# A change to a kernel

A Trainium2 kernel in raw Bass. Each change is traced through the code before it is run; then its result is given, and at the end why.

## The inputs

From the reference program:

~~~python
D_MODEL = 1024
BATCH = 1
SEQ = 2048
DEPTH = 1
CHUNK = 64
RET_HEADS = 4
RET_DK = 128
RET_DV = 128
GDN_HEADS = 4
GDN_DK = 128
GDN_DV = 128
CONV_WIDTH = 4
D_FF = 4 * D_MODEL
ROPE_BASE = 10000.0
NORM_EPS = 1e-6
RET_QK_W = RET_HEADS * RET_DK
RET_W = RET_HEADS * RET_DV
GDN_QK_W = GDN_HEADS * GDN_DK
GDN_W = GDN_HEADS * GDN_DV
MIX_W = RET_W + GDN_W
CONV_CH = 2 * GDN_QK_W + GDN_W
D_IN = 2 * RET_QK_W + 2 * RET_W + 2 * GDN_QK_W + 2 * GDN_W + 2 * GDN_HEADS
N_MOD = 6
kernel_name = "hybrid_retention_gdn_adaln_block"
_drawn_inputs = setup_inputs
def setup_inputs(seed: int = 0) -> dict:
    key = jax.random.key(seed)
    ks = jax.random.split(key, 20)
    f32 = jnp.float32
    nrm = lambda k, shape, s: jax.random.normal(k, shape, f32) * s
    dt = jnp.exp(jax.random.uniform(ks[7], (DEPTH, GDN_HEADS), f32, np.log(1e-3), np.log(1e-1)))
    return {
        "x": nrm(ks[0], (BATCH, SEQ, D_MODEL), 1.0),
        "c": nrm(ks[1], (BATCH, D_MODEL), 1.0),
        "ada_w": nrm(ks[2], (DEPTH, D_MODEL, N_MOD * D_MODEL), 0.5 * D_MODEL ** -0.5),
        "ada_b": nrm(ks[3], (DEPTH, N_MOD * D_MODEL), 0.02),
        "norm_mix_w": 1.0 + nrm(ks[4], (DEPTH, D_MODEL), 0.02),
        "w_in": nrm(ks[5], (DEPTH, D_MODEL, D_IN), D_MODEL ** -0.5),
        "conv_w": nrm(ks[6], (DEPTH, CONV_WIDTH, CONV_CH), CONV_WIDTH ** -0.5),
        "a_log": jnp.log(jax.random.uniform(ks[8], (DEPTH, GDN_HEADS), f32, 1.0, 16.0)),
        "dt_bias": dt + jnp.log(-jnp.expm1(-dt)),
        "ret_norm_w": 1.0 + nrm(ks[9], (DEPTH, RET_W), 0.02),
        "gdn_norm_w": 1.0 + nrm(ks[10], (DEPTH, GDN_DV), 0.02),
        "w_out": nrm(ks[11], (DEPTH, MIX_W, D_MODEL), MIX_W ** -0.5),
        "norm_mlp_w": 1.0 + nrm(ks[12], (DEPTH, D_MODEL), 0.02),
        "w_ff1": nrm(ks[13], (DEPTH, D_MODEL, D_FF), D_MODEL ** -0.5),
        "w_ff2": nrm(ks[14], (DEPTH, D_FF, D_MODEL), D_FF ** -0.5),
        "norm_final_w": 1.0 + nrm(ks[15], (D_MODEL,), 0.02),
    }
def setup_inputs(seed=0):
    import zlib
    import numpy as np
    out = dict(_drawn_inputs(seed))
    spreads = {}
    factors = {'norm_mix_w': 8.0,
     'a_log': 2.884,
     'ret_norm_w': 28.47,
     'gdn_norm_w': 27.304,
     'norm_mlp_w': 21.592,
     'norm_final_w': 7.884}
    for name, (base, spread) in spreads.items():
        noise = np.random.default_rng([zlib.crc32(name.encode()), seed]).standard_normal(out[name].shape)
        drawn = base * np.exp(spread * noise) if base else spread * noise
        out[name] = __import__('jax').numpy.asarray(drawn.astype(out[name].dtype))
    for name, factor in factors.items():
        out[name] = (out[name] * factor).astype(out[name].dtype)
    return out
~~~

## The kernel

This version passes the check below. Parts that the changes do not touch are left out, as marked.

~~~python
from contextlib import ExitStack
import numpy as np
import concourse.bass as bass
from concourse import mybir
ACT = mybir.ActivationFunctionType
ALU = mybir.AluOpType
AX = mybir.AxisListType
F32 = mybir.dt.float32
F32R = mybir.dt.float32r
P = 128
D = 1024
SEQ = 2048
NT = 512
NB = SEQ // NT
KT = D // P
HEADS = 4
UNITS = NB * HEADS
SUB = NT // P
CHUNK = 64
FF = 4 * D
# ... lines 21 to 23 left out
HIST = TAPS - 1
UNIT = 8
GK, GQ, GV, RK, RQ, RV, RG, GZ = range(UNIT)
FFG = 4
NG = FF // P // FFG
NRAW = 2
HALVES = 4
LEVELS = 7
SLOTS = 64
# ... lines 33 to 37 left out
PROJ, OUT, FF1, FF2 = range(4)
def dense_plan():
    def proj(n, i):
        return (PROJ, n, i, 0)
    def ff(b, g):
        return [(FF1, b, g, i) for i in range(FFG)], [(FF2, b, g, i) for i in range(FFG)]
    tiles = [proj(0, i) for i in range(UNIT)]
    slots = []
    for n in range(UNITS + 1):
        b, u = n // HEADS, n % HEADS
        p = [proj(n + 1, i) for i in range(UNIT)]
        if b == 0:
            new, per = p, [1] * SLOTS
        elif n == UNITS:
            new = [(OUT, b - 1, j, 0) for j in range(KT)]
            one, two = zip(*[ff(b - 1, g) for g in range(NG)])
            new += list(one[0]) + list(one[1])
# ... lines 55 to 61 stand in the diff
            new = p[0:4] + o + p[4:8] + one + two
            per = [3] * SLOTS
        elif u < HEADS - 1:
            new = []
            for g in (2 * u - 1, 2 * u):
                one, two = ff(b - 1, g)
                at = 0 if g % 2 else 4
                new += [p[at]] + one[0:2] + [p[at + 1]] + one[2:4] + [p[at + 2]] + two[0:2] + [p[at + 3]] + two[2:4]
            per = [3] * SLOTS
        else:
            (a5, c5), (a6, c6), (a7, c7) = (ff(b - 1, g) for g in (5, 6, 7))
            if n + 1 < UNITS:
                new = (a5[0:3] + p[0:1] + a5[3:4] + p[1:2] + c5[0:2] + p[2:3] + c5[2:4] + a6[0:1] + a6[1:4] + p[3:4]
                       + c6[0:2] + p[4:5] + c6[2:3] + c6[3:4] + a7[0:2] + p[5:6] + a7[2:4] + p[6:7] + c7[0:1]
# ... lines 76 to 83 stand in the diff
    return tiles, slots
TILES, WINDOWS = dense_plan()
TILE_AT = {t: g for g, t in enumerate(TILES)}
def steps(n, s):
    first, per = WINDOWS[n]
    at = first + sum(per[:s])
    return range(at, at + per[s])
def weight_index(tile):
    kind, b, x, y = tile
    if kind == PROJ:
        return b % HEADS * UNIT + x
    if kind == OUT:
        return HEADS * UNIT + x
    return HEADS * UNIT + KT + 2 * FFG * x + (FFG if kind == FF2 else 0) + y
GROUP_OF, TAKEN = [], []
for _tile in TILES:
    GROUP_OF.append(len(TAKEN))
    _kind, _b, _x, _y = _tile
    if _kind == PROJ:
        TAKEN.append(("proj_evac", UNIT * _b + _x + 1))
    elif _kind == OUT:
        TAKEN.append(("out_evac", KT * _b + _x + 1))
    elif _kind == FF1:
        TAKEN.append(("ff1_evac", NG * FFG * _b + FFG * _x + _y + 1))
# ... lines 108 to 114 stand in the diff
KEPT = {x: i + 1 for i, x in enumerate(x for x in NORMS[1:] if x[0] != "m")}
RING_AT = {}
for _b in range(NB):
    if _b + 1 < NB:
        for _kind in ("sq", "xn"):
            for _j in range(KT):
                RING_AT[_kind, _b + 1, _j] = len(RING_AT)
    for _j in range(2 * HEADS - 1):
        RING_AT["mix", _b, _j] = len(RING_AT)
RING_USES = sorted(RING_AT, key=RING_AT.get)
def ring_free(at):
    kind, b, j = RING_USES[at]
# ... lines 127 to 151 left out
def build(nc, xT, w_all, w_gate, ada_w, c_col, ada_b, norms, par, masks, cos, sin, gate_par, out):
    ctx = ExitStack()
    with ctx:
        def sb(name, shape, dt=F32):
            return ctx.enter_context(nc.sbuf_tensor(name, shape, dt))
        S = {n: ctx.enter_context(nc.semaphore(n)) for n in SEMAPHORES}
        mixed_kept = nc.dram_tensor("mixed_kept", (NB, 2 * HEADS, P, NT), F32, kind="Internal").ap()
        hT = sb("hT", [P, 2, KT, NT], F32R)
        mT = sb("mT", [P, 2, KT, NT], F32R)
        w2 = sb("w2", [P, 2, HALVES, 4 * P], F32R)
        raw = sb("raw", [P, NRAW, KT * P])
        x1 = sb("x1", [P, KT, NT])
        hid = sb("hid", [P, 2, FFG, NT], F32R)
# ... lines 165 to 173 stand in the diff
        T, U, X, Lm, bD = yk, yv, sqk, sqq, gs
        kdec, smask, ymix = th, swp, th
        conv_at = {GK: yk, GQ: LT, GV: orr}
        tanh_at = {GK: th, GQ: sqk, GV: sqq}
        pg = sb("pg", [P, 3, HIST + NT])
        pr = sb("pr", [P, 5, NT])
        gts = sb("gts", [P, 2, NT])
        rot = sb("rot", [P, 2, NT])
        vret = sb("vret", [P, NT])[:, :]
        io = sb("io", [P, 4, NT])
        row1 = sb("row1", [P, NT])
        cs = sb("cs", [P, 2, NT])
# ... lines 186 to 198 left out
        A1, B1, GA, A2, B2, GM, WF = (ab[:, 48 + i * KT:48 + (i + 1) * KT] for i in range(7))
# ... lines 200 to 214 left out
        acc = ctx.enter_context(nc.psum_tensor("acc", [P, 2, 512], F32))
        pm = ctx.enter_context(nc.psum_tensor("pm", [P, 6, 512], F32))
        bA, bB, bC, bD_, bE, bF = (pm[:, i, :] for i in range(6))
# ... lines 218 to 237 left out
        gateT = io[:, 3, :]
# ... lines 239 to 244 left out
        def ada_slot(k):
            at = 4 * ada_at[k]
            return mixing[:, at:at + 4, :].rearrange("p a n -> p (a n)")
        ada_acc = [x.rearrange("p a n -> p (a n)") for x in (io[:, :, :], x1[:, 0:4, :], x1[:, 4:8, :])]
        def used(tile):
# ... lines 250 to 255 stand in the diff
        @block.sync
        def _(e):
            e.dma_start(ab[:, 104:112], c_col).then_inc(S["mod_par_in"], 16)
            e.dma_start(ab[:, 112:160], ada_b).then_inc(S["mod_par_in"], 16)
# ... lines 260 to 267 left out
            for k in range(3 * KT):
# ... lines 269 to 272 left out
                if k == 3:
                    load(0)
                    load(1)
                    e.dma_start(x1[:, :, :], xT[0]).then_inc(S["x1_in"], 16)
                    e.dma_start(lmask[:, :, :], masks[:, 4:4 + LEVELS, :]).then_inc(S["lmask_in"], 16)
# ... lines 278 to 285 left out
        def _(e):
            def dense(d):
                g, k = divmod(d, KT)
                kind, b, i, y = TILES[g]
# ... lines 290 to 294 left out
                group = GROUP_OF[g]
                if kind == FF2:
# ... lines 297 to 299 left out
                    name, count = TAKEN[group - 2]
                    e.wait_ge(S[name], count)
                if kind == PROJ:
                    x = hT[:, :, k, :]
# ... lines 304 to 310 stand in the diff
                        e.wait_ge(S["mix_l"], 2 * (b + 1))
                elif kind == FF1:
                    x = mT[:, :, k, :]
                    if i == 0 and y == 0:
                        e.wait_ge(S["h_lo"], KT * SPLIT["m", b] + k + 1)
                else:
                    x = hidden(b, i)[:, :, k % 4, :]
                    if y == 0 and half == 0:
                        e.wait_ge(S["hid_lo"], NG * FFG * b + FFG * i + k + 1)
                bank = acc[:, group % 2, :]
                slot = local % HALVES
                at = k % 4
# ... lines 323 to 327 left out
                if k % 4 == 3:
                    m.then_inc(S["w_used"], 1)
# ... lines 330 to 337 left out
            def gate_rows(b, bank):
                e.wait_ge(S["h_lo"], KT * (SPLIT["h", b] + 1))
# ... lines 340 to 355 left out
            def mix(n, s):
# ... lines 357 to 365 left out
                if s == 9:
# ... lines 367 to 373 left out
                    turn(bD_, pr[:, RV - RK, :]).then_inc(S["rt_out"], 1)
# ... lines 375 to 390 left out
                if s == 16:
# ... lines 392 to 395 left out
                    four(bD_, smask, vret).then_inc(S["r_upd"], 1)
# ... lines 397 to 409 left out
                if 22 <= s <= 42 and s % 4 == 2:
                    l = (s - 22) // 4 + 1
                    e.wait_ge(S["lvl_mask"], (LEVELS - 1) * n + l)
                    if l == 1:
                        e.wait_ge(S["t_ready"], n + 1)
                    else:
                        e.wait_ge(S["t_next"], (LEVELS - 2) * n + l - 1)
                        turn(bF, T).then_inc(S["t_turned"], 1)
                    four(bE, Lm, T).then_inc(S["x_out"], 1)
                if 24 <= s <= 44 and s % 4 == 0:
                    l = (s - 24) // 4 + 1
                    e.wait_ge(S["x_ready"], (LEVELS - 1) * n + l)
                    if l > 1:
                        e.wait_ge(S["u_turned"], (LEVELS - 2) * n + l - 1)
# ... lines 424 to 426 left out
                    if l < LEVELS - 1:
                        four(bB, U, X).then_inc(S["y_out"], 1)
                    else:
                        four(bF, X, U).then_inc(S["y_out"], 1)
# ... lines 431 to 433 left out
                if s in range(46, 62, 4):
                    t = (s - 46) // 4
                    if t == 0:
                        e.wait_ge(S["u_next"], n + 1)
# ... lines 438 to 444 left out
                if s in range(49, 65, 4):
                    t = (s - 49) // 4
                    e.wait_ge(S["vnew_ready"], SUB * n + t + 1)
                    if t == 0:
                        e.wait_ge(S["kd_ready"], n + 1)
                        e.wait_ge(S["ro_steps"], 6 * n + 6)
                        if u == 0 and n:
                            e.wait_ge(S["xn_ready"], KT * (SPLIT["m", n // HEADS - 1] + 1))
                        if u == 3 and n + 1 < UNITS:
                            e.wait_ge(S["gate_steps"], GSTEPS * (n // HEADS + 1) + 2)
                    e.matmul(sub(bD_, t), sub(knat, t), rv_[:, 1, :], start=True, stop=True).then_inc(S["upd_out"], 1)
                    e.matmul(sub(bA, t), sub(attn, t), rv_[:, 1, :], start=True, stop=True).then_inc(S["o2_out"], 1)
            def turned_out(n):
                e.wait_ge(S["go_steps"], 6 * n + 6)
                turn(bE, og).then_inc(S["go_t"], 1)
# ... lines 460 to 480 left out
            for n in range(UNITS + 1):
                b, u = n // HEADS, n % HEADS
                for s in range(SLOTS):
                    for d in steps(n, s):
                        dense(d)
# ... lines 486 to 494 stand in the diff
                    if u == 0 and b >= 1:
                        if s == 34:
                            if n < UNITS:
                                e.wait_ge(S["ro_steps"], 6 * n + 2)
                            column_sums(NORM["m", b - 1], bD_)
                        if s == 36:
                            row_everywhere(NORM["m", b - 1], bD_)
                    if u == 2 and b + 1 < NB:
                        if s == 40:
                            e.wait_ge(S["mix_r"], n + 1)
                            column_sums(NORM["h", b + 1], bC)
# ... lines 506 to 516 left out
        def _(e):
            def hi(local):
                tile = local // 2
                e.wait_ge(RAWSEM[tile % NRAW], 16 * (tile // NRAW + 1))
                if local >= HALVES:
                    e.wait_ge(S["w_used"], local - HALVES + 1)
                e.activation(w2[:, 0, local % HALVES, :], raw[:, tile % NRAW, local % 2 * NT:(local % 2 + 1) * NT],
                             ACT.Copy).then_inc(S["w_hi"], 1)
            def square(n, j, x):
                kind, b = NORMS[n]
                if j == 0 and n:
                    e.wait_ge(S["colsum_ready"], n)
                    before, at = NORMS[n - 1]
                    if before == "f":
                        e.wait_ge(S["o_ready"], KT * (at + 1))
                    else:
                        e.wait_ge(S["xn_ready"], KT * (SPLIT[before, at] + 1))
                if j == 1 and n and NORMS[n - 1][0] == "f":
                    for q in OSEM:
                        e.wait_ge(q, 32 * (NORMS[n - 1][1] + 1))
                if j >= 3:
                    e.wait_ge(S["sq_added"], (KT - 1) * n + j - 2)
                dst = sqrow if j == 0 else io[:, j % 2, :]
                e.activation(dst, x, ACT.Square).then_inc(S["sq_ready"], 1)
            def modulated(hn, dst, A, B, j):
# ... lines 542 to 547 left out
                e.activation(dst[:, 0, j, :], io[:, 2 + j % 2, :], ACT.Copy).then_inc(S["h_hi"], 1)
            def next_h(b, j):
                if j == 0:
                    e.wait_ge(S["w_used"], used((PROJ, HEADS * b - 1, UNIT - 1, 0)))
                modulated(SPLIT["h", b], hT, A1, B1, j)
            def h_for_mlp(b, j):
                if j == 0:
                    e.wait_ge(S["w_used"], used((OUT, b, KT - 1, 0)))
# ... lines 556 to 560 left out
            def evac(g):
                _, n, i, _ = TILES[g]
                e.wait_ge(S["w_used"], 2 * g + 2)
# ... lines 564 to 573 left out
                dst = pg[:, i, HIST:HIST + NT] if i < 3 else pr[:, i - 3, :]
                e.activation(dst, acc[:, GROUP_OF[g] % 2, :], ACT.Copy).then_inc(S["proj_evac"], 1)
            def hidden_high(b, g, i):
                f = NG * FFG * b + FFG * g + i
                if i == 0 and b == NB - 1 and g % 2:
                    e.wait_ge(S["mix_l"], 2 * NB)
                if i == 0 and b == NB - 1 and g >= 2:
                    e.wait_ge(S["w_used"], used((FF2, b, g - 2, FFG - 1)))
                elif i == 0 and b == NB - 1 and g == 0:
                    e.wait_ge(S["w_used"], used((FF2, b - 1, NG - 1, FFG - 1)))
                elif i == 0 and b < NB - 1 and (b or g):
                    e.wait_ge(S["w_used"], used((FF2, b, g - 1, FFG - 1) if g else (FF2, b - 1, NG - 1, FFG - 1)))
                e.wait_ge(S["ff1_evac"], f + 1)
                e.activation(hidden(b, g)[:, 0, i, :], ffs[:, i % 2, :], ACT.Copy).then_inc(S["hid_hi"], 1)
            def dense(d):
                g, k = divmod(d, KT)
                kind, b, i, y = TILES[g]
# ... lines 591 to 594 left out
                if k == KT - 1 and kind == PROJ:
                    evac(g)
                if k == KT - 1 and kind == FF1:
                    f = NG * FFG * b + FFG * i + y
                    e.wait_ge(S["w_used"], 2 * g + 2)
                    e.wait_ge(S["ff1_evac"], f)
# ... lines 601 to 611 stand in the diff
                if at >= RING:
                    name, count = ring_free(at - RING)
                    e.wait_ge(S[name], count)
                sem, _, dst = ring_in(key)
                if kind == "mix":
                    n = HEADS * b + j % HEADS
                    if j < HEADS:
                        e.wait_ge(S["mr_kept"], 16 * (n + 1))
                    else:
                        e.wait_ge(S["mg_kept"], 16 * ((HEADS - 1) * b + j - HEADS + 1))
                    e.dma_start(dst, mixed_kept[b, j]).then_inc(sem, 16)
# ... lines 623 to 633 stand in the diff
                    e.wait_ge(S["rot_q"], m)
                    e.wait_ge(S["r_upd"], m)
                    e.activation(swp[0:64, :], pr[64:128, 0, :], ACT.Copy).then_inc(S["swap_k"], 1)
                    e.activation(swp[64:128, :], pr[0:64, 0, :], ACT.Copy).then_inc(S["swap_k"], 1)
                if s == 44:
                    e.wait_ge(S["conv_steps"], 12 * m + 4)
                    e.activation(tanh_at[GV], conv_at[GV], ACT.Tanh, scale=0.5).then_inc(S["tanh_v"], 1)
                if s == 47:
                    e.wait_ge(S["proj_evac"], UNIT * m + RQ + 1)
                    e.wait_ge(S["rot_k"], m + 1)
                    e.activation(swp[0:64, :], pr[64:128, 1, :], ACT.Copy).then_inc(S["swap_q"], 1)
                    e.activation(swp[64:128, :], pr[0:64, 1, :], ACT.Copy).then_inc(S["swap_q"], 1)
                if s == 48:
                    e.wait_ge(S["conv_steps"], 12 * m + 8)
                    e.wait_ge(S["y_out"], (LEVELS - 1) * m)
                    e.activation(tanh_at[GQ], conv_at[GQ], ACT.Tanh, scale=0.5).then_inc(S["tanh_q"], 1)
                if s == 53:
                    e.wait_ge(S["conv_steps"], 12 * m + 12)
                    e.wait_ge(S["mr_kept"], 16 * m)
                    e.activation(tanh_at[GK], conv_at[GK], ACT.Tanh, scale=0.5).then_inc(S["tanh_k"], 1)
            def mix(n, s):
# ... lines 655 to 660 left out
                if s == 9:
                    e.wait_ge(S["rt_out"], n + 1)
                    e.wait_ge(S["y_k"], n + 1)
                    e.activation(kdec, bC, ACT.Copy, scale=par_col(n, C_KDEC)).then_inc(S["kdec_r"], 1)
                    e.activation(vret, bD_, ACT.Copy).then_inc(S["v_r"], 1)
                if s == 10 and n and u:
                    e.wait_ge(S["mix_g"], n)
                    e.dma_start(mixed_kept[n // HEADS, HEADS + u - 1], og).then_inc(S["mg_kept"], 16)
                if s == 12:
# ... lines 670 to 672 left out
                    e.activation(vnat, bB, ACT.Copy, scale=0.5).then_inc(S["v_nat"], 1)
# ... lines 674 to 676 left out
                if s == 15:
                    e.wait_ge(S["kt_out"], n + 1)
                    e.activation(kT, bE, ACT.Copy).then_inc(S["kt_ready"], 1)
                if s == 20:
                    e.wait_ge(S["t_first_out"], n + 1)
                    e.activation(T, bE, ACT.Copy).then_inc(S["t_ready"], 1)
                if 22 <= s <= 42 and s % 4 == 2:
                    l = (s - 22) // 4 + 1
                    if l > 1:
                        e.wait_ge(S["y_out"], (LEVELS - 1) * n + l - 1)
                        e.wait_ge(S["t_turned"], (LEVELS - 2) * n + l - 1)
                        e.activation(U, bF, ACT.Copy).then_inc(S["u_turned"], 1)
                    e.wait_ge(S["x_out"], (LEVELS - 1) * n + l)
                    e.activation(X, bE, ACT.Copy).then_inc(S["x_ready"], 1)
# ... lines 691 to 693 left out
                if s == 38:
                    e.wait_ge(S["mix_r"], n + 1)
                    e.dma_start(mixed_kept[n // HEADS, u], ymix).then_inc(S["mr_kept"], 16)
# ... lines 697 to 703 left out
            def gdn_square(m):
                e.wait_ge(S["go_steps"], 6 * m + 2)
                e.activation(Dm, og, ACT.Square).then_inc(S["gsq"], 1)
# ... lines 707 to 710 left out
            e.activation(wgs[:, 0, :, :], wg[:, :, :], ACT.Copy).then_inc(S["wg_split"], 1)
# ... lines 712 to 727 left out
            e.dma_start(x1[:, :, :], xT[0]).then_inc(S["x1_in"], 16)
            for s in range(SLOTS):
                front(0, s)
            for n in range(UNITS + 1):
                b, u = n // HEADS, n % HEADS
                for s in range(SLOTS):
                    for d in steps(n, s):
                        dense(d)
                    if s == 1 and n:
                        gdn_square(n - 1)
                    if n < UNITS:
# ... lines 739 to 752 stand in the diff
                    if u == 2 and b + 1 < NB:
                        if s == 0:
                            for j in range(RING):
                                ring_load("sq", b + 1, j)
                        if 10 <= s < 10 + 3 * KT and (s - 10) % 3 == 0:
                            j = (s - 10) // 3
                            sem, count, x = ring_in(("sq", b + 1, j))
                            e.wait_ge(sem, count)
                            square(NORM["h", b + 1], j, x)
# ... lines 762 to 795 left out
            for j in range(KT):
                e.wait_ge(S["o_ready"], KT * (NB - 1) + j + 1)
                e.dma_start(out[NB - 1, :, j, :], io[:, j % 4, :]).then_inc(OSEM[j % 4], 16)
            for q in OSEM:
                e.wait_ge(q, 32 * NB)
        @block.vector
        def _(e):
            one = 1.0
            def scaled_sums(n, bank):
                e.wait_ge(S["colsum_ready"], n + 1)
                e.tensor_scalar(ms, bank[:, 0:2 * SUB:2], 1.0 / D, EPS, ALU.mult, ALU.add).then_inc(S["ms_ready"], 1)
# ... lines 807 to 809 left out
            def add_square(n, j):
                e.wait_ge(S["sq_ready"], KT * n + j + 1)
                if j > 1:
                    e.wait_ge(S["sq_added"], (KT - 1) * n + j - 1)
                e.tensor_tensor(sqrow, sqrow, io[:, j % 2, :], ALU.add).then_inc(S["sq_added"], 1)
            def normed(hn, row, j, x):
                if j >= 2:
                    e.wait_ge(S["hf_ready"], KT * hn + j - 1)
                e.tensor_tensor(io[:, j % 2, :], x, row, ALU.mult).then_inc(S["xn_ready"], 1)
            def next_normed(b, j):
                if j == 0:
                    e.wait_ge(S["row_kept"], KEPT["h", b])
                sem, count, x = ring_in(("xn", b, j))
                e.wait_ge(sem, count)
                normed(SPLIT["h", b], row1[:, :], j, x)
            def keep_row(n, bank):
                e.wait_ge(S["row_ready"], n + 1)
                e.tensor_copy(row1[:, :], bank).then_inc(S["row_kept"], 1)
            def out_tile(b, j):
                if j == 0:
# ... lines 830 to 836 stand in the diff
            def gates_copy(m, bank):
                e.wait_ge(S["gate_rows"], m + 1)
                e.tensor_scalar(gateT[0:8, :], bank[0:8, :], one, None, ALU.mult).then_inc(S["gate_copied"], 1)
            def gates(m, k, bank):
# ... lines 841 to 882 left out
            def conv(m, order, i, taps):
                y = conv_at[i]
                cw = para[:, m % HEADS, TAPS * i:TAPS * i + TAPS]
                for j in taps:
                    if j == 0:
                        e.tensor_scalar(y, pg[:, i, 0:NT], cw[:, 0:1], None, ALU.mult).then_inc(S["conv_steps"], 1)
                    else:
                        e.wait_ge(S["conv_steps"], 12 * m + TAPS * order + j)
                        e.scalar_tensor_tensor(out=y, in0=pg[:, i, j:j + NT], scalar=cw[:, j:j + 1],
                                               in1=y, op0=ALU.mult, op1=ALU.add).then_inc(S["conv_steps"], 1)
            def front(m, s):
                u = m % HEADS
                if s == 39:
                    e.wait_ge(S["proj_evac"], UNIT * m + 3)
                    e.wait_ge(S["conv_steps"], 12 * m)
                    h3 = hist[:, u, :].rearrange("p (a c) -> p a c", a=3)
                    e.tensor_scalar(pg[:, :, 0:HIST], h3, one, None, ALU.mult).then_inc(S["front_start"], 1)
                    e.wait_ge(S["front_start"], 2 * m + 1)
                    e.tensor_scalar(h3, pg[:, :, NT:NT + HIST], one, None, ALU.mult).then_inc(S["front_start"], 1)
# ... lines 902 to 905 left out
                if s == 42:
                    e.wait_ge(S["lvl_mask"], (LEVELS - 1) * m)
# ... lines 908 to 913 left out
                if s == 47:
                    e.wait_ge(S["x_out"], (LEVELS - 1) * m)
# ... lines 916 to 922 left out
            def twice_silu(tanh, n, y, t, x, done):
                e.wait_ge(tanh, n + 1)
                e.scalar_tensor_tensor(out=y, in0=t, scalar=one, in1=x, op0=ALU.add, op1=ALU.mult).then_inc(done, 1)
            def rotate(n, i, swap, sin_, cos_, done):
# ... lines 927 to 930 left out
                e.tensor_tensor(rot[:, i, :], rot[:, i, :], swp, ALU.add).then_inc(done, 1)
            def mix(n, s):
# ... lines 933 to 959 left out
                if s in (16, 20, 24, 28):
# ... lines 961 to 964 left out
                    e.scalar_tensor_tensor(out=s_ret(n), in0=s_ret(n), scalar=par_col(n, C_SDEC),
                                           in1=sub(bA, t), op0=ALU.mult, op1=ALU.add).then_inc(S["r_state"], 1)
# ... lines 967 to 970 left out
                if 24 <= s <= 44 and s % 4 == 0:
                    l = (s - 24) // 4 + 1
                    e.wait_ge(S["y_out"], (LEVELS - 1) * n + l)
                    if l < LEVELS - 1:
                        if l > 1:
                            e.wait_ge(S["t_next"], (LEVELS - 2) * n + l - 1)
# ... lines 977 to 979 left out
                    else:
                        e.wait_ge(S["u_turned"], (LEVELS - 2) * (n + 1))
                        e.tensor_tensor(U, U, bF, ALU.subtract).then_inc(S["u_next"], 1)
                if s == 28:
                    e.tensor_scalar(orr, bC, par_col(n, C_QDEC), None, ALU.mult).then_inc(S["ro_steps"], 1)
                    e.wait_ge(S["ro_steps"], 6 * n + 1)
                    e.tensor_tensor(orr, orr, bD_, ALU.add).then_inc(S["ro_steps"], 1)
                    e.wait_ge(S["ro_steps"], 6 * n + 2)
                    e.tensor_reduce(rme, by_sub(orr), AX.X, ALU.add).then_inc(S["ro_steps"], 1)
                    e.wait_ge(S["ro_steps"], 6 * n + 3)
                    e.scalar_tensor_tensor(out=by_sub(orr), in0=over_tokens(rme), scalar=-1.0 / P, in1=by_sub(orr),
                                           op0=ALU.mult, op1=ALU.add).then_inc(S["ro_steps"], 1)
                if s == 32:
                    e.wait_ge(S["rsq"], n + 1)
                    e.tensor_reduce(rva, by_sub(th), AX.X, ALU.add).then_inc(S["rvar"], 1)
                    e.wait_ge(S["rvar"], n + 1)
                    e.tensor_scalar(rva, rva, 4.0 / P, 4 * EPS, ALU.mult, ALU.add).then_inc(S["ro_steps"], 1)
# ... lines 997 to 1003 left out
                if s in range(46, 62, 4):
# ... lines 1005 to 1010 left out
                    e.scalar_tensor_tensor(out=rv_[:, 0, :], in0=sub(bB, t), scalar=negc[:, t:t + 1],
                                           in1=sub(vnat, t), op0=ALU.mult, op1=ALU.add).then_inc(S["r_ready"], 1)
                if s in range(49, 65, 4):
# ... lines 1014 to 1016 left out
                    e.scalar_tensor_tensor(out=s_gdn(n), in0=s_gdn(n), scalar=eg[:, 8 + t:9 + t],
                                           in1=sub(bD_, t), op0=ALU.mult, op1=ALU.add).then_inc(S["g_state"], 1)
            def tail(m, s):
                if s == 0:
# ... lines 1021 to 1023 left out
                    e.tensor_tensor(by_sub(og), by_sub(bF), over_tokens(eg[:, 0:4]), ALU.mult).then_inc(S["go_steps"], 1)
                    e.wait_ge(S["go_steps"], 6 * m + 1)
                    e.tensor_tensor(og, og, bA, ALU.add).then_inc(S["go_steps"], 1)
                    e.wait_ge(S["nq_ready"], m + 1)
                    e.tensor_tensor(gtm, nq, nq, ALU.mult).then_inc(S["gfac"], 1)
                if s == 1:
                    e.wait_ge(S["gsq"], m + 1)
                    e.tensor_reduce(gva, by_sub(Dm), AX.X, ALU.add).then_inc(S["go_steps"], 1)
# ... lines 1032 to 1035 left out
                    e.tensor_scalar(gtm, gtm, 4.0 / (P * DK), 4 * EPS, ALU.mult, ALU.add).then_inc(S["gvar"], 1)
                if s == 2:
# ... lines 1038 to 1041 left out
                    e.tensor_tensor(by_sub(og), by_sub(og), over_tokens(gfa), ALU.mult).then_inc(S["go_steps"], 1)
                if s == 3 and m + 1 < UNITS:
                    twice_silu(S["tanh_q"], m + 1, yq, tanh_at[GQ], conv_at[GQ], S["y_q"])
                if s == 4 and m + 1 < UNITS:
                    twice_silu(S["tanh_v"], m + 1, yv, tanh_at[GV], conv_at[GV], S["y_v"])
                if s == 8:
                    e.wait_ge(S["go_t"], m + 1)
                    e.scalar_tensor_tensor(out=og, in0=bE, scalar=par_col(m, C_GDNW), in1=gts[:, 1, :], op0=ALU.mult,
# ... lines 1050 to 1058 stand in the diff
                kind, b, i, y = TILES[g]
                if kind == OUT and k == KT - 1:
                    if i == 0:
                        e.wait_ge(S["x1_in"], 32)
                    if b and i == 0:
                        e.wait_ge(S["x1_lo_in"], 16 * b)
# ... lines 1065 to 1072 stand in the diff
                    f = NG * FFG * b + FFG * i + y
                    e.wait_ge(S["w_used"], 2 * g + 2)
                    if f >= 2:
                        e.wait_ge(S["hid_lo"], f - 1)
                    e.wait_ge(S["ff1_relu"], f + 1)
                    e.scalar_tensor_tensor(out=ffs[:, y % 2, :], in0=acc[:, GROUP_OF[g] % 2, :], scalar=0.0, in1=ffr[:, :],
                                           op0=ALU.max, op1=ALU.mult).then_inc(S["ff1_evac"], 1)
                if kind == FF2 and k % 4 == 3:
                    o = 2 * y + k // 4
                    f = 2 * NG * FFG * b + 2 * FFG * i + o
                    e.wait_ge(S["w_used"], 2 * g + k // 4 + 1)
                    if i:
# ... lines 1085 to 1094 stand in the diff
            e.memset(hist[:, :, :], 0.0).then_inc(S["host_consts"], 1)
            e.wait_ge(S["silu_c"], 2)
            e.wait_ge(S["mod_par_in"], 64)
            e.tensor_scalar(negA, negA, -1.0, None, ALU.mult).then_inc(S["silu_v"], 1)
            e.tensor_scalar(scol, scol, one, None, ALU.add).then_inc(S["silu_v"], 1)
# ... lines 1100 to 1117 left out
            e.tensor_tensor(mod[:, 0:16], bC[:, 0:32:2], adab[:, 0:16], ALU.add).then_inc(S["mod_steps"], 1)
# ... lines 1119 to 1142 left out
            e.tensor_tensor(mod[:, 16:48], bC[:, 32:96:2], adab[:, 16:48], ALU.add).then_inc(S["mod_steps"], 1)
            e.wait_ge(S["mod_steps"], 4)
            e.tensor_copy(GA, mod[:, 16:24]).then_inc(S["mod_steps"], 1)
            e.tensor_copy(B2, mod[:, 24:32]).then_inc(S["mod_steps"], 1)
            e.tensor_copy(GM, mod[:, 40:48]).then_inc(S["mod_steps"], 1)
            e.tensor_copy(WF, nrm[:, 16:24]).then_inc(S["mod_steps"], 1)
# ... lines 1149 to 1153 left out
            for s in range(SLOTS):
# ... lines 1155 to 1157 left out
            twice_silu(S["tanh_v"], 0, yv, tanh_at[GV], conv_at[GV], S["y_v"])
            for n in range(UNITS + 1):
                b, u = n // HEADS, n % HEADS
                for s in range(SLOTS):
                    for d in steps(n, s):
# ... lines 1163 to 1185 stand in the diff
                    if u == 0 and b >= 1:
                        m = NORM["m", b - 1]
                        if s == 33:
                            add_square(m, KT - 1)
                        if s == 34:
                            scaled_sums(m, bD_)
                        if s == 35:
                            diagonal(m)
                        if s == 36:
# ... lines 1195 to 1201 stand in the diff
                            add_square(h, (s - 12) // 3)
                        if s == 40:
                            scaled_sums(h, bC)
                        if s == 42:
# ... lines 1206 to 1232 left out
        def _(e):
# ... lines 1234 to 1241 left out
            def low_part(hn, dst, j):
                e.wait_ge(S["h_hi"], KT * hn + j + 1)
                e.tensor_tensor(dst[:, 1, j, :], io[:, 2 + j % 2, :], dst[:, 0, j, :].bitcast(F32),
                                ALU.subtract).then_inc(S["h_lo"], 1)
            def hidden_low(b, g, i):
                e.wait_ge(S["hid_hi"], NG * FFG * b + FFG * g + i + 1)
                e.tensor_tensor(hidden(b, g)[:, 1, i, :], ffs[:, i % 2, :], hidden(b, g)[:, 0, i, :].bitcast(F32),
# ... lines 1249 to 1255 stand in the diff
                if k % 4 == 0 and 2 * g + k // 4 + 3 < 2 * len(TILES):
                    lo(2 * g + k // 4 + 3)
                if k == 3 and TILES[g - 1][0] == FF1:
                    hidden_low(*TILES[g - 1][1:])
            def front(m, s):
                if s == 40:
                    e.wait_ge(S["r_cross"], SUB * m)
                    e.wait_ge(S["proj_evac"], UNIT * m + RK + 1)
                    e.wait_ge(S["cs_in"], 32 + 32 * (m // HEADS))
                    e.tensor_tensor(rot[:, 0, :], pr[:, 0, :], cs[:, 0, :], ALU.mult).then_inc(S["rot_cos_k"], 1)
                if s == 42:
                    e.wait_ge(S["proj_evac"], UNIT * m + RQ + 1)
# ... lines 1268 to 1272 left out
            def mix(n, s):
# ... lines 1274 to 1285 left out
                if 18 <= s <= 38 and s % 4 == 2:
# ... lines 1287 to 1289 left out
                    else:
                        e.wait_ge(S["x_out"], (LEVELS - 1) * n + l - 1)
# ... lines 1292 to 1308 left out
            for j in range(KT):
                low_part(0, hT, j)
            for i in range(UNIT):
# ... lines 1312 to 1314 left out
            for s in range(SLOTS):
                front(0, s)
            for n in range(UNITS + 1):
                b, u = n // HEADS, n % HEADS
                for s in range(SLOTS):
                    for d in steps(n, s):
# ... lines 1321 to 1327 stand in the diff
                    if n + 1 < UNITS:
                        front(n + 1, s)
                    if u == 0 and b >= 1:
                        if s == 34:
                            rms_power(NORM["m", b - 1])
                        if 36 <= s <= 39:
                            low_part(SPLIT["m", b - 1], mT, 2 * (s - 36))
                            low_part(SPLIT["m", b - 1], mT, 2 * (s - 36) + 1)
                    if u == 2 and b + 1 < NB:
                        if s == 41:
                            rms_power(NORM["h", b + 1])
# ... lines 1339 to 1379 left out
def layout(x, c, ada_w, ada_b, norm_mix_w, w_in, conv_w, a_log, dt_bias, ret_norm_w, gdn_norm_w, w_out,
# ... lines 1381 to 1389 left out
    for u in range(HEADS):
        for i in range(UNIT):
            at = first[i] + u * P
# ... lines 1393 to 1395 left out
    for g in range(NG):
        for i in range(FFG):
            at = (g * FFG + i) * P
# ... lines 1399 to 1438 left out
~~~

## The check

Each version is built for the chip and then run in the instruction-level simulator with its race detector on. The run must end, and the outputs must be finite and agree with the reference within bounds. A version can fail by a data race, a semaphore race, a deadlock, NaN or inf, wrong values, a read of memory that it has not written, or a refusal by the build. The simulator fills memory that was never written with NaN and refuses most reads of bytes that still belong to an earlier tile.

## Change 1, to the kernel above

~~~diff
--- before.py
+++ after.py
@@ -55,7 +55,9 @@
             for g in range(2, NG):
                 new += list(two[g - 2]) + list(one[g])
             new += list(two[NG - 2]) + list(two[NG - 1])
-            per = [0] * 8 + [3] * 21 + [1] + [0] * 10 + [22] * 23 + [6]
+            held = ff(b - 2, NG - 1)[1]
+            new = held[0:2] + new[0:KT] + held[2:4] + new[KT:]
+            per = [2] * 8 + [3] * 21 + [1] + [2] * 6 + [4] + [0] * 3 + [22] * 23 + [6]
         elif u == 0:
             o = [(OUT, b - 1, j, 0) for j in range(KT)]
             one, two = ff(b - 1, 0)
@@ -76,8 +78,8 @@
                        + p[7:8] + c7[1:4])
                 per = [4] * SLOTS
             else:
-                new = a5 + c5 + a6 + c6 + a7 + c7
-                per = [3] * SLOTS
+                new = a5 + c5 + a6 + c6 + a7
+                per = [3, 2] * (SLOTS // 2)
         assert sum(per) == KT * len(new), n
         slots.append((KT * len(tiles), per))
         tiles += new
@@ -108,7 +110,7 @@
     else:
         TAKEN.append(("ff2_evac", 2 * NG * FFG * _b + 2 * FFG * _x + 2 * _y + 1))
         TAKEN.append(("ff2_evac", 2 * NG * FFG * _b + 2 * FFG * _x + 2 * _y + 2))
-NORMS = [("h", 0), ("h", 1), ("m", 0), ("h", 2), ("f", 0), ("m", 1), ("h", 3), ("f", 1), ("m", 2), ("f", 2), ("m", 3),
+NORMS = [("h", 0), ("h", 1), ("m", 0), ("h", 2), ("f", 0), ("m", 1), ("h", 3), ("f", 1), ("m", 2), ("m", 3), ("f", 2),
          ("f", 3)]
 NORM = {x: i for i, x in enumerate(NORMS)}
 SPLIT = {x: i for i, x in enumerate(x for x in NORMS if x[0] != "f")}
@@ -165,9 +167,12 @@
         ffs = sb("ffs", [P, 2, NT])
         ffr = sb("ffr", [P, NT])
         xr = sb("xr", [P, RING, NT])
+        last_residual = nc.sbuf_tensor("x1_late", [P, KT, NT], F32)
+        x1_late = last_residual.__enter__()
         late_hidden = nc.sbuf_tensor("hid_late", [P, 2, FFG, NT], F32R)
         hid_late = late_hidden.__enter__()
         late_hidden.__exit__(None, None, None)
+        last_residual.__exit__(None, None, None)
         mixing = sb("mixing", [P, 16, NT])
         (yk, sqk, sqq, gs, LT, orr, th, swp,
          yq, yv, knat, kT, vnat, Dm, attn, og) = (mixing[:, i, :] for i in range(16))
@@ -250,6 +255,10 @@
             return 2 * TILE_AT[tile] + 2
         def hidden(b, g):
             return hid_late if b == NB - 1 and g % 2 else hid
+        def mixed(b):
+            return hT if b == NB - 1 else mT
+        def residual(b):
+            return x1_late if b == NB - 1 else x1
         def ring_in(key):
             at = RING_AT[key]
             return RINGSEM[at % RING], 16 * (at // RING + 1), xr[:, at % RING, :]
@@ -304,7 +313,7 @@
                     if i == 0 and b % HEADS == 0:
                         e.wait_ge(S["h_lo"], KT * SPLIT["h", b // HEADS] + k + 1)
                 elif kind == OUT:
-                    x = mT[:, :, k, :]
+                    x = mixed(b)[:, :, k, :]
                     if i == 0 and k < KT - 1:
                         e.wait_ge(S["ms_lo"], (2 * HEADS - 1) * b + k + 1)
                     elif i == 0:
@@ -486,9 +495,9 @@
                     if s == 7 and n:
                         turned_out(n - 1)
                     if u == 0 and b >= 2:
-                        if s == 3:
+                        if s == (44 if n == UNITS else 3):
                             column_sums(NORM["f", b - 2], bC)
-                        if s == 5:
+                        if s == (46 if n == UNITS else 5):
                             row_everywhere(NORM["f", b - 2], bC)
                     if n < UNITS:
                         mix(n, s)
@@ -601,11 +610,11 @@
                     e.activation(ffr[:, :], acc[:, GROUP_OF[g] % 2, :], ACT.Relu).then_inc(S["ff1_relu"], 1)
                 if k == KT - 1 and kind == OUT:
                     e.wait_ge(S["out_evac"], KT * b + i + 1)
-                    square(NORM["m", b], i, x1[:, i, :])
-                if k % 4 == 3 and kind == FF2 and i == NG - 1:
+                    square(NORM["m", b], i, residual(b)[:, i, :])
+                if k % 4 == 3 and kind == FF2 and i == NG - 1 and b != NB - 2:
                     o = 2 * y + k // 4
                     e.wait_ge(S["ff2_evac"], 2 * NG * FFG * b + 2 * FFG * i + o + 1)
-                    square(NORM["f", b], o, x1[:, o, :])
+                    square(NORM["f", b], o, residual(b)[:, o, :])
             def ring_load(kind, b, j):
                 key = (kind, b, j)
                 at = RING_AT[key]
@@ -623,11 +632,13 @@
                 else:
                     e.dma_start(dst, xT[b, :, j, :]).then_inc(sem, 16)
             def mixed_high(b, j):
-                if j == 0 and b:
+                if j == 0 and b == NB - 1:
+                    e.wait_ge(S["w_used"], used((PROJ, UNITS - 1, UNIT - 1, 0)))
+                elif j == 0 and b:
                     e.wait_ge(S["w_used"], used((FF1, b - 1, NG - 1, FFG - 1)))
                 sem, count, x = ring_in(("mix", b, j))
                 e.wait_ge(sem, count)
-                e.activation(mT[:, 0, j, :], x, ACT.Copy).then_inc(S["ms_hi"], 1)
+                e.activation(mixed(b)[:, 0, j, :], x, ACT.Copy).then_inc(S["ms_hi"], 1)
             def front(m, s):
                 if s == 41:
                     e.wait_ge(S["proj_evac"], UNIT * m + RK + 1)
@@ -739,14 +750,26 @@
                         mix(n, s)
                     if n + 1 < UNITS:
                         front(n + 1, s)
-                    if u == 0 and b >= 2 and s in (7, 8, 9):
-                        for j in {7: (0, 1, 2, 3), 8: (4, 5), 9: (6, 7)}[s]:
+                    if n == UNITS and s in (41, 42):
+                        if s == 41:
+                            e.wait_ge(S["ff2_evac"], 2 * NG * FFG * (NB - 1))
+                        for j in range(4 * (s - 41), 4 * (s - 40)):
+                            square(NORM["f", b - 2], j, x1[:, j, :])
+                    put = s - 41 if n == UNITS else s
+                    if u == 0 and b >= 2 and put in (7, 8, 9):
+                        for j in {7: (0, 1, 2, 3), 8: (4, 5), 9: (6, 7)}[put]:
                             e.wait_ge(S["o_ready"], KT * (b - 2) + j + 1)
                             e.dma_start(out[b - 2, :, j, :], io[:, j % 4, :]).then_inc(OSEM[j % 4], 16)
-                            if j == 3:
+                            if j == 3 and n < UNITS:
                                 e.dma_start(x1[:, 0:4, :], xT[b - 1, :, 0:4, :]).then_inc(S["x1_lo_in"], 16)
-                            if j == 7:
+                            if j == 7 and n < UNITS:
                                 e.dma_start(x1[:, 4:8, :], xT[b - 1, :, 4:8, :]).then_inc(S["x1_hi_in"], 16)
+                    if n == UNITS - 1 and s == 47:
+                        e.wait_ge(S["y_out"], (LEVELS - 1) * UNITS)
+                        e.wait_ge(S["u_next"], UNITS)
+                        e.wait_ge(S["mr_kept"], 16 * UNITS)
+                        e.dma_start(x1_late[:, 0:4, :], xT[NB - 1, :, 0:4, :]).then_inc(S["x1_lo_in"], 16)
+                        e.dma_start(x1_late[:, 4:8, :], xT[NB - 1, :, 4:8, :]).then_inc(S["x1_hi_in"], 16)
                     if u == 0 and b >= 1 and 36 <= s <= 39:
                         for j in (2 * (s - 36), 2 * (s - 36) + 1):
                             h_for_mlp(b - 1, j)
@@ -830,7 +853,7 @@
                     e.wait_ge(S["row_kept"], KEPT["f", b])
                 if j >= 4:
                     e.wait_ge(OSEM[j % 4], 16 * (2 * b + 1))
-                e.scalar_tensor_tensor(out=io[:, j % 4, :], in0=x1[:, j, :], scalar=WF[:, j:j + 1], in1=row1[:, :],
+                e.scalar_tensor_tensor(out=io[:, j % 4, :], in0=residual(b)[:, j, :], scalar=WF[:, j:j + 1], in1=row1[:, :],
                                        op0=ALU.mult, op1=ALU.mult).then_inc(S["o_ready"], 1)
             def ht(x16):
                 return x16.rearrange("p (h t) -> p h t", t=SUB)
@@ -1050,9 +1073,10 @@
                                            op1=ALU.mult).then_inc(S["mix_g"], 1)
                     if m % HEADS == HEADS - 1:
                         e.wait_ge(S["mix_g"], m + 1)
-                        e.tensor_scalar(mT[:, 0, KT - 1, :], og, one, None, ALU.mult).then_inc(S["mix_l"], 1)
+                        dst = mixed(m // HEADS)
+                        e.tensor_scalar(dst[:, 0, KT - 1, :], og, one, None, ALU.mult).then_inc(S["mix_l"], 1)
                         e.wait_ge(S["mix_l"], 2 * (m // HEADS) + 1)
-                        e.tensor_tensor(mT[:, 1, KT - 1, :], og, mT[:, 0, KT - 1, :].bitcast(F32),
+                        e.tensor_tensor(dst[:, 1, KT - 1, :], og, dst[:, 0, KT - 1, :].bitcast(F32),
                                         ALU.subtract).then_inc(S["mix_l"], 1)
             def dense(d):
                 g, k = divmod(d, KT)
@@ -1065,8 +1089,8 @@
                     if b and i == 4:
                         e.wait_ge(S["x1_hi_in"], 16 * b)
                     e.wait_ge(S["w_used"], 2 * g + 2)
-                    e.scalar_tensor_tensor(out=x1[:, i, :], in0=acc[:, GROUP_OF[g] % 2, :], scalar=GA[:, i:i + 1],
-                                           in1=x1[:, i, :], op0=ALU.mult, op1=ALU.add).then_inc(S["out_evac"], 1)
+                    e.scalar_tensor_tensor(out=residual(b)[:, i, :], in0=acc[:, GROUP_OF[g] % 2, :], scalar=GA[:, i:i + 1],
+                                           in1=residual(b)[:, i, :], op0=ALU.mult, op1=ALU.add).then_inc(S["out_evac"], 1)
                     if i >= 2:
                         add_square(NORM["m", b], i - 1)
                 if kind == FF1 and k == KT - 1:
@@ -1085,10 +1109,10 @@
                         e.wait_ge(S["ff2_evac"], f - 2 * FFG + 1)
                     else:
                         e.wait_ge(S["out_evac"], KT * (b + 1))
-                    e.scalar_tensor_tensor(out=x1[:, o, :], in0=acc[:, (GROUP_OF[g] + k // 4) % 2, :],
-                                           scalar=GM[:, o:o + 1], in1=x1[:, o, :], op0=ALU.mult,
+                    e.scalar_tensor_tensor(out=residual(b)[:, o, :], in0=acc[:, (GROUP_OF[g] + k // 4) % 2, :],
+                                           scalar=GM[:, o:o + 1], in1=residual(b)[:, o, :], op0=ALU.mult,
                                            op1=ALU.add).then_inc(S["ff2_evac"], 1)
-                    if i == NG - 1 and o >= 2:
+                    if i == NG - 1 and o >= 2 and b != NB - 2:
                         add_square(NORM["f", b], o - 1)
             e.memset(mhalf, -0.5).then_inc(S["host_consts"], 1)
             e.memset(states[:, :, :, :], 0.0).then_inc(S["host_consts"], 1)
@@ -1163,23 +1187,27 @@
                         dense(d)
                     if n:
                         tail(n - 1, s)
+                    if n == UNITS and 41 <= s < 43:
+                        for j in range(max(1, 4 * (s - 41)), 4 * (s - 40)):
+                            add_square(NORM["f", b - 2], j)
                     if u == 0 and b >= 2:
                         f = NORM["f", b - 2]
-                        if s == 1:
+                        at = s - 41 if n == UNITS else s
+                        if at == 1 and n < UNITS:
                             add_square(f, KT - 1)
-                        if s == 3:
+                        if at == 3:
                             scaled_sums(f, bC)
-                        if s == 4:
+                        if at == 4:
                             diagonal(f)
-                        if s == 5:
+                        if at == 5:
                             keep_row(f, bC)
-                        if s in (6, 7):
-                            for j in (0, 1) if s == 6 else (2, 3):
+                        if at in (6, 7):
+                            for j in (0, 1) if at == 6 else (2, 3):
                                 out_tile(b - 2, j)
                     if n < UNITS:
                         mix(n, s)
-                    if u == 0 and b >= 2 and s in (8, 9):
-                        for j in (4, 5) if s == 8 else (6, 7):
+                    if u == 0 and b >= 2 and at in (8, 9):
+                        for j in (4, 5) if at == 8 else (6, 7):
                             out_tile(b - 2, j)
                     if n + 1 < UNITS:
                         front(n + 1, s)
@@ -1195,7 +1223,7 @@
                             e.wait_ge(S["row_ready"], m + 1)
                         if 36 <= s <= 39:
                             for j in (2 * (s - 36), 2 * (s - 36) + 1):
-                                normed(SPLIT["m", b - 1], bD_, j, x1[:, j, :])
+                                normed(SPLIT["m", b - 1], bD_, j, residual(b - 1)[:, j, :])
                     if u == 2 and b + 1 < NB:
                         h = NORM["h", b + 1]
                         if 15 <= s < 15 + 3 * (KT - 1) and s % 3 == 0:
@@ -1249,7 +1277,7 @@
                                 ALU.subtract).then_inc(S["hid_lo"], 1)
             def mixed_low(b, j):
                 e.wait_ge(S["ms_hi"], (2 * HEADS - 1) * b + j + 1)
-                e.tensor_tensor(mT[:, 1, j, :], ring_in(("mix", b, j))[2], mT[:, 0, j, :].bitcast(F32),
+                e.tensor_tensor(mixed(b)[:, 1, j, :], ring_in(("mix", b, j))[2], mixed(b)[:, 0, j, :].bitcast(F32),
                                 ALU.subtract).then_inc(S["ms_lo"], 1)
             def dense(d):
                 g, k = divmod(d, KT)
@@ -1321,7 +1349,7 @@
                         dense(d)
                     if s == 2 and n:
                         gdn_power(n - 1)
-                    if u == 0 and b >= 2 and s == 4:
+                    if u == 0 and b >= 2 and s == (45 if n == UNITS else 4):
                         rms_power(NORM["f", b - 2])
                     if n < UNITS:
                         mix(n, s)
~~~

### Trace

1. Inventory, in diff order.
 - Plan: FF2(2,7) moves from unit 15 into `n == UNITS`, with new `per` lists.
 - `NORMS`: ("m",3) and ("f",2) swap.
 - SBUF: `x1_late` is added under `mixing`; `hid_late` moves up.
 - Helpers: `mixed(b)` gives `hT` for block 3, `residual(b)` gives `x1_late`.
 - PE: OUT reads `mixed(b)`; the f2 column sums move to slots 44/46.
 - ACT: squares for f2 leave `dense` for slots 41/42, out DMAs move to slots 48..50, `mixed_high` has another wait, and the `x1_late` DMAs sit at n=15, s=47.
 - Vector: `residual`, `mixed`, the shifted f2 steps. GpSimd: `mixed_low`, `rms_power` at 45.

2. Plan counts. Unit 15 has 4+4+4+4+4 = 20 tiles, 160 steps; `[3, 2] * 32` gives 160. The last window had 72 tiles and now has 76, 608 steps. Its list is 16+63+1+12+4+0+506+6 = 608, over 8+21+1+6+1+3+23+1 = 64 slots. The assertion holds. Groups, `TAKEN`, `TILE_AT` and weight indices derive from `TILES`, so they follow.

3. Placement at n=16: held 0,1 in s0..7; OUT(3) in s8..29; held 2,3 in s30..36; FF1(3,0) from s40. Does `hid` survive? FF2(2,7) reads `hid`; the next writer is `hidden_high(3,0,0)`, which waits `used((FF2, b - 1, NG - 1, FFG - 1))`. That closes it. The a7[3] tile is followed by held[0], so `hidden_low` at k==3 still sees FF1 at g-1. PE reaches k=3 in s1; GpSimd reaches it in s1 also, before `gdn_power` in s2.

4. Addresses. `x1_late` takes 8*2048 = 16384 B and `hid_late` 2*4*2048 = 16384 B, together the 32768 B of `mixing`. The exits are in reverse order, so the peak does not grow. `x1_late` lies on yk, sqk, sqq, gs, LT, orr, th, swp; `hid_late` on yq .. og.

5. Is `hid_late` over `og` safe? Its first write, g=1, waits `mix_l` >= 8. The eighth increment is the vector subtract that is the last reader of `og`. Dm, attn and knat feed earlier links (`go_steps`, `o2_out`, `upd_out`) ahead of it. Closed.

6. Does the `x1_late` DMA at n=15, s=47 hit live data? It waits `y_out` 96, `u_next` 16, `mr_kept` 256.
 - T and Lm are read by `four(bE, Lm, T)` and X by the last `four(bF, X, U)`; both are complete at `y_out` 96, since matmuls finish in program order. U is yv, slot 9, outside.
 - LT feeds the level masks, complete behind `x_out`. The front overwrites it on `lvl_mask` alone, which agrees.
 - swp as `smask` is read by the `r_upd` matmuls, earlier on PE.
 - orr and th end in `mix_r` and the kept DMA, `mr_kept` 256.
 - gs, named bD: its uses are in omitted lines. No printed line after s=44 of unit 15 reads it.
 Of `mixing`, the printed later slots use knat, vnat, attn, og and Dm. No printed conflict remains.

7. `x1_lo_in` counts: n=8 gives 16, n=12 gives 32, n=15 gives 48. OUT(3,0) waits 16*3 = 48, and hi likewise at i=4. Could the third increment meet the wait for 32? ACT has waited for `out_evac` of block 2 in n=12, and that evacuation follows the vector wait. Closed. At n=16 no reload occurs, so x1 keeps block 2.

8. `hT` as block 3's mix. Its last matmul reader is PROJ(15,7), in window 14. `mixed_high(3,0)` waits for exactly that. Gate rows of block 3 precede it, since unit 11 already waits for those gate steps. The vector write of k=7 comes after `go_t`, which PE raises later than PROJ. The removed wait on FF1(2,7) guarded mT; mT is now written first by `h_for_mlp(3,0)`, which waits OUT(3,7), later than FF1(2,7) on PE. A deadlock from an earlier call site is excluded, because the former wait was for a tile of window 15.

9. Norm indices: m3=9, f2=10, f3=11; `SPLIT` and `KEPT` come out unchanged. Execution order is m3 (squares s10..29, finish s39), then f2 (s41 on), then f3. `square(10,0)` waits `colsum_ready` 10 and, since before is m3, `xn_ready`. `square(9,·)` sees m2 before it; f1's OSEM was waited in m2's squares. f3 sees f2: `o_ready` 24 and OSEM 96, each queue having six 16s. All consistent.

10. Squares and adds. ACT s41: j=0..3, where j=3 needs `sq_added` 71, vector's j=1 add in s41. ACT s42: j=7 needs 75, the j=5 add in s42. Vector adds run 1..3, then 4..7, totalling 77. The `ff2_evac` 192 wait orders x1's final values; held ends at s36. Removed squares and adds use matching conditions, `b != NB - 2`. f0 and f1 keep `at == 1`.

11. Could the 22-step slots deadlock? PE at s44 runs dense, then column sums, needing vector s42. Vector scales at s44, GpSimd powers at s45, vector diagonals at s45, PE rows at s46, vector keeps at s46. Each engine does its dense part of the slot first, and no dense part needs a later helper. Out tiles: vector s47, 48 give j 0..3; ACT s48 stores them; vector s49 waits OSEM, then 4,5; ACT s49 stores. Acyclic. `at` is assigned in the same `u == 0 and b >= 2` case before its second use.

12. io reuse: out tile j=2 writes io[2] in s48. Its last m3 reader is GpSimd `low_part`; PE waits `h_lo` in FF1(3,0), and vector evacuates that tile on `w_used` first. bC at s44: its unit 15 readers on the vector engine precede the f2 adds that column sums depend on. m3 uses bD_, so no bank is shared. The kept row in `row1` is written and read by vector. Closed.

13. Operands: F32 residual tiles replace F32 ones, F32R `hT` replaces F32R `mT`, and the scratch shapes match. No engine gets a new kind of access.

14. Weighing: no fault was found in plan, counts, norms or overlays. The riskiest access is the `x1_late` DMA at n=15, s=47, closed by `e.wait_ge(S["y_out"], (LEVELS - 1) * UNITS)` with the `mr_kept` wait; gs in omitted lines remains the residue. The forecast is a pass.

Verdict before the run: it passes the check (chance of passing: 82 in 100).

### Result

The version passed the check.

## Why change 1 passed

A near version deadlocked:

~~~text
DeadlockException: Deadlock detected!
simulate(): machine quiescent with 53 timeline(s) still parked — deadlock:
  core 0 I-14081: parked on SemWait { wait: SyncWait { sync_type: semaphore, id: 215, ant_name: Some("vnew_ready"), wait_mode: sem_ge_imm, wait_value: Some(63), wait_reg: None }, receive_overhead_ns: 29 }
  core 0 I-21273: parked on SemWait { wait: SyncWait { sync_type: semaphore, id: 110, ant_name: Some("w_used"), wait_mode: sem_ge_imm, wait_value: Some(680), wait_reg: None }, receive_overhead_ns: 4 }
  core 0 I-26352: parked on SemWait { wait: SyncWait { sync_type: semaphore, id: 143, ant_name: Some("ff1_relu"), wait_mode: 
~~~

From that version to this one (the hunks that bear on the fault; 2 others are left out):

~~~diff
--- before.py
+++ after.py
@@ -256,4 +256,6 @@
         def hidden(b, g):
             return hid_late if b == NB - 1 and g % 2 else hid
+        def mixed(b):
+            return hT if b == NB - 1 else mT
         def residual(b):
             return x1_late if b == NB - 1 else x1
@@ -312,5 +314,5 @@
                         e.wait_ge(S["h_lo"], KT * SPLIT["h", b // HEADS] + k + 1)
                 elif kind == OUT:
-                    x = mT[:, :, k, :]
+                    x = mixed(b)[:, :, k, :]
                     if i == 0 and k < KT - 1:
                         e.wait_ge(S["ms_lo"], (2 * HEADS - 1) * b + k + 1)
@@ -631,9 +633,11 @@
                     e.dma_start(dst, xT[b, :, j, :]).then_inc(sem, 16)
             def mixed_high(b, j):
-                if j == 0 and b:
+                if j == 0 and b == NB - 1:
+                    e.wait_ge(S["w_used"], used((PROJ, UNITS - 1, UNIT - 1, 0)))
+                elif j == 0 and b:
                     e.wait_ge(S["w_used"], used((FF1, b - 1, NG - 1, FFG - 1)))
                 sem, count, x = ring_in(("mix", b, j))
                 e.wait_ge(sem, count)
-                e.activation(mT[:, 0, j, :], x, ACT.Copy).then_inc(S["ms_hi"], 1)
+                e.activation(mixed(b)[:, 0, j, :], x, ACT.Copy).then_inc(S["ms_hi"], 1)
             def front(m, s):
                 if s == 41:
~~~

The change thins unit 15 to `per = [3, 2] * (SLOTS // 2)`. FF1(2,7,3) is tile 339, steps 152..159 of that window, so its last matmul moves from slot 53 to slot 63. In the near version `mixed_high(3, 0)` still waited for that tile, because mT was its destination: `used((FF1, b - 1, NG - 1, FFG - 1))` is 2*339+2 = 680, the `w_used` value in the message.

Its call line is left out. ACT likely sat there around slots 54..56. PE was parked on `vnew_ready` 63 = 4*15+2+1, slot 57 of unit 15, before tile 339's last matmul. The third wait, `ff1_relu`, fits the vector engine waiting for a Relu queued behind ACT's wait. A dense wait for tile 339 could also give 680, but the vector engine would meet its own `w_used` 680 before that tile's `ff1_relu`.

In this version block 3's mix goes to hT, whose last projection reader is PROJ(15,7) in window 14, so `e.wait_ge(S["w_used"], used((PROJ, UNITS - 1, UNIT - 1, 0)))` needs nothing later from PE in unit 15. In the original kernel tile 339 ended at slot 53, apparently before the call. The rule comes from the code: each engine runs in program order, so a wait must not need an instruction behind a wait that depends on the blocked engine.

The trace in hindsight. The forecast was right. Step 8 decided it: PROJ(15,7) in window 14 is the wait, and gate rows of block 3 precede it. The recounts hold: 160 and 608 steps, `y_out` 96, `mr_kept` 256, `sq_added` 71, 75 and 77, OSEM 96. What the trace lacked is why the old wait had to go: it never placed tile 339 at slot 63, and it named the `x1_late` DMA as the riskiest access. Step 6 rested on left-out lines for gs, step 8 on the unseen call site of `mixed_high`, and step 12 partly on unseen readers of bC. The pass settles these for the simulator only; nothing was run on a chip.

To carry over. When a change spreads dense work over later slots of a window, recompute the slot of every tile that a wait names and check that the waiting engine does not owe PE something in an earlier slot.
